# A change to a kernel

A Trainium2 kernel in Tile for eight cores. Each change is traced through the code before it is run; then its result is given, and at the end why.

## The inputs

From the reference program:

~~~python
D_MODEL = 2048
BATCH = 1
SEQ = 256
DEPTH = 1
GRID_W = 64
CTX_LEN = 256
EPS = 1e-6
MLA_HEADS = 8
MLA_NOPE = 128
MLA_ROPE = 64
MLA_V = 128
MLA_Q_RANK = 512
MLA_KV_RANK = 512
MLA_SCALE = (MLA_NOPE + MLA_ROPE) ** -0.5
ROPE_BASE = 10000.0
NA_HEADS = 4
NA_HEAD_DIM = 128
NA_KH = 8
NA_KW = 16
NA_SCALE = NA_HEAD_DIM ** -0.5
FN_GROUPS = 4
FN_CH = 128
MLA_WIDTH = MLA_HEADS * MLA_V
NA_WIDTH = NA_HEADS * NA_HEAD_DIM
FN_WIDTH = FN_GROUPS * FN_CH
MIX_WIDTH = MLA_WIDTH + NA_WIDTH + FN_WIDTH
IN_SPLITS = (MLA_Q_RANK, MLA_KV_RANK, MLA_ROPE, NA_WIDTH, NA_WIDTH, NA_WIDTH, FN_WIDTH)
IN_COLS = sum(IN_SPLITS)
D_FF = 5632
CONV_W = 3
Q_BLOCK = 128
kernel_name = 'hybrid_mla_natten_fnet_convffn_prefix'
_drawn_inputs = setup_float32
def setup_float32(seed: int = 0) -> dict:
    key = jax.random.key(0)
    ks = jax.random.split(key, 24)
    D = D_MODEL
    def nrm(k, shape, scale):
        return jax.random.normal(k, shape, jnp.float32) * scale
    return {
        'x': nrm(ks[0], (BATCH, SEQ, D), 1.0),
        'c': nrm(ks[1], (BATCH, D), 1.0),
        'ctx': nrm(ks[2], (BATCH, CTX_LEN, D), 1.0),
        'c_ctx': nrm(ks[3], (D,), 1.0),
        'w_mod': nrm(ks[4], (DEPTH, D, 6 * D), D ** -0.5),
        'b_mod': nrm(ks[5], (DEPTH, 6 * D), 0.02),
        'g_attn': 1.0 + nrm(ks[6], (DEPTH, D), 0.02),
        'g_ffn': 1.0 + nrm(ks[7], (DEPTH, D), 0.02),
        'w_in': nrm(ks[8], (DEPTH, D, IN_COLS), D ** -0.5),
        'g_q': 1.0 + nrm(ks[9], (DEPTH, MLA_Q_RANK), 0.02),
        'w_uq': nrm(ks[10], (DEPTH, MLA_Q_RANK, MLA_HEADS * (MLA_NOPE + MLA_ROPE)), MLA_Q_RANK ** -0.5),
        'g_kv': 1.0 + nrm(ks[11], (DEPTH, MLA_KV_RANK), 0.02),
        'w_ukv': nrm(ks[12], (DEPTH, MLA_KV_RANK, MLA_HEADS * (MLA_NOPE + MLA_V)), MLA_KV_RANK ** -0.5),
        'na_rpb': nrm(ks[13], (DEPTH, NA_HEADS, 2 * NA_KH - 1, 2 * NA_KW - 1), 0.1),
        'w_fnet': nrm(ks[14], (DEPTH, FN_GROUPS, FN_CH, FN_CH), FN_CH ** -0.5),
        'w_out': nrm(ks[15], (DEPTH, MIX_WIDTH, D), MIX_WIDTH ** -0.5),
        'w_up': nrm(ks[16], (DEPTH, D, 2 * D_FF), D ** -0.5),
        'conv_w': nrm(ks[17], (DEPTH, CONV_W, 2 * D_FF), CONV_W ** -0.5),
        'conv_b': nrm(ks[18], (DEPTH, 2 * D_FF), 0.02),
        'w_down': nrm(ks[19], (DEPTH, D_FF, D), D_FF ** -0.5),
        'g_final': 1.0 + nrm(ks[20], (D,), 0.02),
    }
def setup_float32(seed=0):
    import zlib
    import numpy as np
    out = dict(_drawn_inputs(seed))
    spreads = {}
    factors = {'g_attn': 8.0,
     'g_ffn': 3.832,
     'g_q': 8.0,
     'g_kv': 8.0,
     'na_rpb': 8.0,
     'conv_b': 4.87,
     'g_final': 2.891}
    for name, (base, spread) in spreads.items():
        noise = np.random.default_rng([zlib.crc32(name.encode()), seed]).standard_normal(out[name].shape)
        drawn = base * np.exp(spread * noise) if base else spread * noise
        out[name] = __import__('jax').numpy.asarray(drawn.astype(out[name].dtype))
    for name, factor in factors.items():
        out[name] = (out[name] * factor).astype(out[name].dtype)
    return out
def setup_inputs():
    return {k: jnp.asarray(v).astype(jnp.bfloat16) for k, v in setup_float32(0).items()}
~~~

## The kernel

This version passes the check below. Parts that the changes do not touch are left out, as marked.

~~~python
import math
import numpy as np
import ml_dtypes
import concourse.bass as bass
from concourse import mybir
from concourse.kernels.custom_comms.operand import DstId, remote_transfer
from concourse.libnrt import PhysicalAddress, get_dma_mask_from_physical, logical_to_physical_core_id
BF = mybir.dt.bfloat16
F32 = mybir.dt.float32
HF = mybir.dt.float16
U16 = mybir.dt.uint16
ACT = mybir.ActivationFunctionType
OP = mybir.AluOpType
AX = mybir.AxisListType
EPS = 1e-6
MLA_SCALE = (128 + 64) ** -0.5
NA_SCALE = 128 ** -0.5
CORES = ("core_a", "core_b", "hbm")
GROUPS = [list(range(8))]
NEG = -1e30
def input_shard_spec():
    return {
        "x": (None, None, CORES),
        "ctx": (None, None, CORES),
        "w_out": (None, None, CORES),
        "w_down": (None, None, CORES),
        "w_ukv": (None, None, CORES),
    }
def _constants():
# ... lines 30 to 36 left out
    big = np.concatenate([np.cos(ang), np.sin(ang), mask[::-1]], 1)
# ... lines 38 to 40 left out
    C = (np.cos(a2) * s).reshape(2, 128, 2, 128)
    S = (-np.sin(a2) * s).reshape(2, 128, 2, 128)
# ... lines 43 to 53 left out
def kernel(tc, ins, outs):
    nc = tc.nc
    out = outs[0]
    c_big, c_dft, c_rope = _constants()
    t_big = nc.inline_tensor(c_big, name="c_big")
    t_dft = nc.inline_tensor(c_dft, name="c_dft")
    t_rope = nc.inline_tensor(c_rope, name="c_rope")
    V, A, T, G, SP = nc.vector, nc.scalar, nc.tensor, nc.gpsimd, nc.sync
    sync_dep = mybir.DependencyInfo(mybir.DependencyClass.Sync, mybir.DependencyReason.DATA)
    with tc.sbuf_pool(name="ov", bufs=1) as ov, tc.sbuf_pool(name="wt", bufs=1) as wp, tc.sbuf_pool(name="sb", bufs=1) as sb, \
            tc.psum_pool(name="ps", bufs=8) as pp, \
            tc.manual_schedule(engines={mybir.EngineType.PE, mybir.EngineType.DVE, mybir.EngineType.Activation, mybir.EngineType.SP, mybir.EngineType.Pool}):
        def psum(dt=F32):
            return pp.tile([128, 512 if dt == F32 else 1024], dt, tag="bank", name="bank")
        def st(shape, dt, name):
            return sb.tile(shape, dt, name=name)
        stream = []
        def wdma(out_ap, in_ap, after=None, ahead=1150000):
            d = SP.dma_start(out=out_ap, in_=in_ap)
            if after is not None:
                tc.add_manual_dep(d.ins, after.ins.name, sync_dep, reason="exchange first")
            run = in_ap.shape[-1] * 2
            size = 2 * math.prod(in_ap.shape) * (1 if run >= 512 else 2)
            total = 0
            for prev, n in reversed(stream):
                total += n
                if total >= ahead:
                    tc.add_manual_dep(d.ins, prev.ins.name, sync_dep, reason="stream depth")
                    break
            stream.append((d, size))
            return d
        dummy = st([128, 1], F32, "dummy")
        V.memset(dummy[:], 0.0)
        def preload(func, in_ap):
            A.activation(out=dummy[0:in_ap.shape[0], :], in_=in_ap, func=func, scale=0.0)
        pid = SP.partition_id()
        head = pid // 2
        half = pid % 2
        preload(ACT.Silu, dummy[:])
        xc = ov.tile([128, 4, 256], BF, name="xc", offset=72 * 1024)
        A.dma_start(out=xc[:, 0:2, :], in_=ins["x"][0].rearrange("(t p) c -> p t c", p=128))
        A.dma_start(out=xc[:, 2:4, :], in_=ins["ctx"][0].rearrange("(t p) c -> p t c", p=128))
        cc_raw = st([128, 2, 16], BF, "cc_raw")
        A.dma_start(out=cc_raw[:, 0, :], in_=ins["c"][0].rearrange("(p k) -> p k", p=128))
        A.dma_start(out=cc_raw[:, 1, :], in_=ins["c_ctx"].rearrange("(p k) -> p k", p=128))
        big = st([128, 320], BF, "big")
        eye = st([128, 512], BF, "eye")
        V.memset(eye[:], 0.0)
        for i, (base, ch) in enumerate(((0, 1), (-127, 1))):
            e = eye[:, i * 128:i * 128 + 128]
            G.affine_select(out=e, in_=e, compare_op=OP.not_equal, fill=1.0, base=base, pattern=[[-1 if i == 0 else 1, 128]], channel_multiplier=ch)
        og = ov.tile([128, 8, 256], HF, name="og", offset=0)
        nfg = ov.tile([128, 2, 8, 128], HF, name="nfg", offset=4 * 1024)
        cg = ov.tile([128, 8, 2, 256], HF, name="cg", offset=8 * 1024)
        cst = st([128, 8, 2], F32, "cst")
        sst = st([128, 8, 4], F32, "sst")
        hT = ov.tile([128, 2, 8, 256], HF, name="hT", offset=16 * 1024 + 256)
        krq = st([128, 8, 4, 8], HF, "krq")
        krg = st([128, 8, 4, 8], HF, "krg")
        xg = st([128, 8, 516], BF, "xg")
        xsg = st([128, 8, 6], U16, "xsg")
        kvbA = ov.tile([128, 2, 512], HF, name="kvbA", offset=48 * 1024 + 256)
        kvbB = ov.tile([128, 384], HF, name="kvbB", offset=50 * 1024 + 256)
        def open_block(bufs, n):
            cm = tc.collective(replica_groups=GROUPS, shared_outs=bufs, sems=n)
            return cm, cm.__enter__()
        def bcast(cc, i, dst, src, repeat):
            cc.remote_dma_broadcast_einops(dst, src, remote_sem=cc.sems[i], repeat=repeat)
            cc.wait_inc(cc.sems[i], 16, acquire=[dst])
        def sends(cc, *steps):
            for arm in tc.SwitchCoreId([mybir.EngineType.Pool]):
                r = arm.logical % 8
                for i, plan, far, near in steps:
                    free, transfers, todo = 0xFFFF, [], []
                    for d, dst, src in plan(r):
                        to = logical_to_physical_core_id(arm.logical - r + d, arm.node_id_4, trn_type="TRN2")
                        mask = get_dma_mask_from_physical(int(arm) % 128, to)
                        todo.append((bin(mask).count("1"), mask, PhysicalAddress.from_phys(to, node_id=arm.node_id_4), dst, src))
                    for n, mask, pa, dst, src in sorted(todo, key=lambda e: e[0]):
                        mine = 0
                        for e in [e for e in range(16) if mask & free & 1 << e][:near if n == 16 else far]:
                            mine |= 1 << e
                        free &= ~mine
                        assert bin(mine).count("1") == (near if n == 16 else far)
                        transfers.append(remote_transfer(dst_ids=[DstId(rid=pa.rid, pnc=pa.pnc)], dma_engine_mask=mine,
                                                         remote_sem=cc.sems[i].sem, src=src, dst=dst))
                    if transfers:
                        cc.remote_dma_fused(transfers)
        blk1, cc1 = open_block([og[:], nfg[:], cg[:], cst[:], sst[:], hT[:], krq[:], krg[:], xg[:], xsg[:], kvbA[:], kvbB[:]], 14)
        prm = st([112, 128], BF, "prm")
        G.dma_start(out=prm[0:96, :], in_=ins["b_mod"][0].rearrange("(k p) -> k p", p=128))
        G.dma_start(out=prm[96:112, :], in_=ins["g_attn"][0].rearrange("(k p) -> k p", p=128))
        prm3 = st([24, 128], BF, "prm3")
        G.dma_start(out=prm3[0:4, :], in_=ins["g_q"][0].rearrange("(k p) -> k p", p=128))
        G.dma_start(out=prm3[4:8, :], in_=ins["g_kv"][0].rearrange("(k p) -> k p", p=128))
        G.dma_start(out=prm3[8:24, :], in_=ins["g_ffn"][0].rearrange("(k p) -> k p", p=128))
        ident, flip = eye[:, 0:128], eye[:, 128:256]
        cosc, sinc, maskc = big[:, 0:128], big[:, 128:256], big[:, 256:320]
        vpid = V.partition_id()
        vhalf = vpid % 2
        thalf = T.partition_id() % 2
        wm = ins["w_mod"][0].rearrange("(p k) (ch c) -> p k ch c", p=128, ch=6)
        wmod = {}
        for ch in (0, 1):
            wmod[ch] = ov.tile([128, 16, 256], BF, name=f"wmod{ch}", offset=(56 + 8 * ch) * 1024)
        for ch in (2, 4, 3, 5):
            wmod[ch] = wp.tile([128, 16, 256], BF, name=f"wmod{ch}", tag="wmodl", bufs=3)
        def ld_mod(ch, after=None, part=(0, 1), n=2, ahead=1150000):
            for kh in part:
                ks = slice(kh * 16 // n, (kh + 1) * 16 // n)
                wdma(wmod[ch][:, ks], wm[:, ks, ch, bass.ds(pid * 256, 256)], after=after, ahead=ahead)
        ld_mod(1)
        ld_mod(0)
        wi = ins["w_in"][0].rearrange("(k p) c -> p k c", p=128)
        def w_in_tile(name, off, col, n=256):
            w = ov.tile([128, 16, n], BF, name=name, offset=off)
            def half_load(kh, after=None):
                wdma(w[:, kh * 8:kh * 8 + 8, :], wi[:, kh * 8:kh * 8 + 8, col], after=after)
            return w, half_load
        w_low, ld_low = w_in_tile("w_low", 24 * 1024 + 256, bass.ds(head * 256, 256))
        w_a, ld_a = w_in_tile("w_a", 32 * 1024 + 256, bass.ds(pid // 4 * 256 + head % 2 * 512 + 1600, 256))
        w_b, ld_b = w_in_tile("w_b", 40 * 1024 + 256, bass.ds(pid // 4 * 256 + head % 2 * 1536 + 1088, 256))
        w_kro = st([128, 2, 64], BF, "w_kro")
        rope = st([128, 2, 2, 64], HF, "rope")
        ld_low(0)
        wdma(w_kro[:], ins["w_in"][0][bass.ds(pid * 256, 256), 1024:1088].rearrange("(t p) c -> p t c", p=128))
        wdma(rope[:].rearrange("p a b c -> p (a b c)"), t_rope[:, :])
        ld_low(1)
        sqd = ov.tile([128, 4, 256], BF, name="sqd", offset=78 * 1024)
        ssp = st([128, 4], F32, "ssp")
        for tt in (0, 1):
            V.scalar_tensor_tensor(out=sqd[:, tt], in0=xc[:, tt], scalar=1.0, in1=xc[:, tt], op0=OP.mult, op1=OP.mult,
                                   accum_out=ssp[:, tt:tt + 1])
        for tt in (2, 3):
# ... lines 188 to 204 left out
        V.memset(epsb[:], EPS)
        def rsqrt_mean(dst, ss, n, shape, name):
            sq_ = st(shape, F32, name + "_sq")
            A.activation(out=sq_[:], in_=ss, func=ACT.Sqrt, bias=epsb[0:shape[0], :], scale=1.0 / n)
            V.reciprocal(out=dst, in_=sq_[:])
        bcast(cc1, 0, sst[:], ssp[:], "R p f -> S p R f")
        w_uq = wp.tile([128, 4, 256], BF, name="w_uq")
        w_ukv = wp.tile([128, 4, 256], BF, name="w_ukv")
        def mod_cols(p, chs):
            for ch in chs:
                for t in range(2):
                    i = (ch * 2 + t) * 2
                    for k in range(16):
                        T.matmul(p[:, i:i + 2], lhsT=wmod[ch][:, k, t * 128:t * 128 + 128], rhs=cs[:, k, :],
                                 start=k == 0, stop=k == 15)
# ... lines 220 to 223 left out
        def mod0(kh):
            for t in range(2):
                for k in range(kh * 8, kh * 8 + 8):
                    T.matmul(pm0[t][:, 0:2], lhsT=wmod[0][:, k, t * 128:t * 128 + 128], rhs=cs[:, k, :], start=k == 0, stop=k == 15)
        ss0 = st([128, 4], F32, "ss0")
        V.tensor_reduce(out=ss0[:], in_=sst[:].rearrange("p s t -> p t s"), axis=AX.X, op=OP.add)
        rs0 = st([128, 4], F32, "rs0")
        rsqrt_mean(rs0[:], ss0[:], 2048, [128, 4], "rs0")
# ... lines 232 to 237 left out
        xn = ov.tile([128, 4, 256], HF, name="xn", offset=74 * 1024)
        for tt in range(4):
            V.tensor_scalar(out=xn[:, tt], in0=xc[:, tt], scalar1=rs0[:, tt:tt + 1], scalar2=None, op0=OP.mult)
        for v in range(2):
            for t in range(2):
# ... lines 243 to 245 left out
        V.tensor_copy(prmT[:], pt[:, 0:112])
        V.tensor_copy(bown[:], prmT[:, 0:96].rearrange("p (ch k) -> p ch k", ch=6)[:, :, bass.ds(vpid * 2, 2)])
        V.tensor_copy(gao[:], prmT[:, bass.ds(vpid * 2 + 96, 2)])
        m1 = st([128, 2, 2, 2], F32, "m1")
        A1 = st([128, 2, 2], F32, "A1")
        V.tensor_tensor(out=m1[:, 1], in0=pm1[:, 4:8].rearrange("p (t v) -> p t v", t=2),
                        in1=bown[:, 1, :].unsqueeze(2).to_broadcast([128, 2, 2]), op=OP.add)
        V.scalar_tensor_tensor(out=A1[:], in0=m1[:, 1], scalar=1.0, in1=gao[:].unsqueeze(2).to_broadcast([128, 2, 2]),
                               op0=OP.add, op1=OP.mult)
        mod0(1)
        pxr = psum(BF)
# ... lines 257 to 260 left out
        for t in range(2):
            V.tensor_scalar(out=m1[:, 0, t], in0=pm0[t][:, 0:2], scalar1=bown[:, 0, t:t + 1], scalar2=None, op0=OP.add)
        hown = ov.tile([128, 2, 8, 256], HF, name="hown", offset=76 * 1024)
        for t in range(2):
            V.tensor_scalar(out=hown[:, t, 0], in0=pxt[0][:, t * 256:t * 256 + 256], scalar1=A1[:, t, 0:1],
                            scalar2=m1[:, 0, t, 0:1], op0=OP.mult, op1=OP.add)
            A.activation(out=hown[:, t, 1], in_=pxt[1][:, t * 256:t * 256 + 256], func=ACT.Identity,
                         scale=A1[:, t, 1:2], bias=m1[:, 0, t, 1:2])
            for v in range(2):
                hi = V.tensor_copy(hown[:, t, 2 + v:8:2], hown[:, t, v].unsqueeze(1).to_broadcast([128, 3, 256]))
            cc1.remote_dma_broadcast_einops(hT[:, t], hown[:, t], remote_sem=cc1.sems[1 + t], rearrange="R p S f -> S p R f")
            cc1.wait_inc(cc1.sems[1 + t], 16, acquire=[hT[:, t]])
        A.copy(out=xsT[:].rearrange("p t c -> p (t c)"), in_=pxr[:, 0:512])
        def h_all(k):
            return hT[:, k % 2, k // 2, :]
        KS = list(range(0, 16, 2)) + list(range(1, 16, 2))
        wdma(w_ukv[:], ins["w_ukv"][0].rearrange("(k p) c -> p k c", p=128), after=hi)
        wdma(w_uq[:], ins["w_uq"][0].rearrange("(k p) c -> p k c", p=128)[:, :, bass.ds(head * 384 + half * 128, 256)])
        w_fn = st([128, 128], BF, "w_fn")
        dft = st([128, 2, 2, 128], BF, "dft")
        nabr = st([128, 157], BF, "nabr")
        rpb = ins["na_rpb"].rearrange("d h a b -> (d h a b)")
        for q in range(2):
            o = rpb[bass.ds(head * 465 - half * 62 + (6 + q) * 31 - 48, 64)]
            SP.dma_start(out=nabr[q * 64:q * 64 + 64], in_=bass.AP(tensor=o.tensor, offset=o.offset, ap=[[1, 64], [1, 157]]))
        wdma(big[:], t_big[:, :])
        ld_a(0)
        wdma(w_fn[:], ins["w_fnet"][0].rearrange("g c d -> (g c) d")[bass.ds(head * 128, 128), :])
        T.transpose(pt[:, 128:152], prm3[:], ident[0:24, 0:24])
        prmT3 = st([128, 24], F32, "prmT3")
        V.tensor_copy(prmT3[:], pt[:, 128:152])
        gown = st([128, 2], F32, "gown")
        V.tensor_copy(gown[:], prmT3[:, bass.ds(vpid // 2 * 2, 2)])
        gfo = st([128, 2], F32, "gfo")
        V.tensor_copy(gfo[:], prmT3[:, bass.ds(vpid * 2 + 8, 2)])
        pw = psum()
        def warm(n):
            for _ in range(n):
                T.matmul(pw[:], lhsT=ident, rhs=eye[:], start=True, stop=True)
        warm(5)
        def rope_nat(dst, pv, tab, t1, t2):
            V.tensor_tensor(out=t1, in0=pv, in1=tab[0], op=OP.mult)
            sv, rv, tv = [z.rearrange("p t (a b c) -> p t a b c", a=2, b=2) for z in (pv, tab[1], t2)]
            for b in range(2):
                V.tensor_tensor(out=tv[:, :, :, b, :], in0=sv[:, :, :, 1 - b, :], in1=rv[:, :, :, b, :], op=OP.mult)
            if dst is not None:
                V.tensor_tensor(out=dst, in0=t1, in1=t2, op=OP.add)
        pkr = psum()
        for tt in range(4):
            for t in range(2):
                T.matmul(pkr[:, tt * 64:tt * 64 + 64], lhsT=hown[:, t, tt // 2, tt % 2 * 128:tt % 2 * 128 + 128], rhs=w_kro[:, t, :],
                         start=t == 0, stop=t == 1)
        krp = st([128, 8, 4, 8], HF, "krp")
        kt1 = st([128, 2, 2, 64], F32, "kt1")
        pkv = pkr[:, 0:256].rearrange("p (t c) -> p t c", t=4)
        rope_nat(None, pkv[:, 0:2], (rope[:, 0], rope[:, 1]), kt1[:, 0], kt1[:, 1])
        krpv = krp[:].rearrange("p s t d -> p t s d")
        V.tensor_tensor(out=krpv[:, 0:2], in0=kt1[:, 0].rearrange("p t (s d) -> p t s d", s=8),
                        in1=kt1[:, 1].rearrange("p t (s d) -> p t s d", s=8), op=OP.add)
        V.tensor_copy(krpv[:, 2:4], pkv[:, 2:4].rearrange("p t (s d) -> p t s d", s=8))
        cc1.remote_dma_broadcast_einops(krq[:].rearrange("p s t d -> p s (t d)"), krp[:].rearrange("p s t d -> p s (t d)"),
                                        remote_sem=cc1.sems[13], rearrange="R p S f -> S p R f")
        cc1.wait_inc(cc1.sems[13], 16, acquire=[krq[:]])
        warm(2)
        pl = [psum(), psum()]
        for k in KS:
            for m in range(2):
                T.matmul(pl[m][:, 0:256], lhsT=w_low[:, k, m * 128:m * 128 + 128], rhs=h_all(k), start=k == KS[0], stop=k == KS[-1])
        low = st([128, 2, 256], HF, "low")
        lst = st([128, 2], F32, "lst")
        V.tensor_scalar(out=low[:, 0], in0=pl[0][:, 0:256], scalar1=gown[:, 0:1], scalar2=None, op0=OP.mult)
        A.mul(out=low[:, 1], in_=pl[1][:, 0:256], mul=gown[:, 1:2])
        lowsq = st([128, 2, 256], HF, "lowsq")
# ... lines 334 to 336 left out
        with nc.allow_low_precision("sum of eight"):
            V.tensor_reduce(out=krs[:], in_=krq[:].rearrange("p r t d -> p (t d) r"), axis=AX.X, op=OP.add)
        bcast(cc1, 4, krg[:].rearrange("p r t d -> p r (t d)"), krs[:], "R p f -> S p R f")
        bcast(cc1, 3, cg[:], low[:], "R p m f -> S p R m f")
        warm(4)
        pst = psum()
        for tt in range(2):
            for m in range(2):
                T.matmul(pst[:, tt:tt + 1], lhsT=lowsq[:, m, tt * 128:tt * 128 + 128], rhs=onesh[:, 0:1], start=m == 0, stop=m == 1)
        lowi = V.tensor_copy(lst[:], pst[:, 0:2])
        bcast(cc1, 9, cst[:], lst[:], "R p f -> S p R f")
        gpid = G.partition_id()
        prm2 = st([88, 64], BF, "prm2")
        for r0, src in ((0, ins["conv_w"][0]), (66, ins["conv_b"])):
            n = src.shape[0]
            for g in range(2):
                for v in range(n):
                    G.dma_start(out=prm2[r0 + v * 22 + g * 11:r0 + v * 22 + g * 11 + 11, :],
                                 in_=src[v, bass.ds(gpid * 704 + g * 5632, 704)].rearrange("(k p) -> k p", p=64))
        gfr = st([1, 256], BF, "gfr")
        G.dma_start(out=gfr[:], in_=ins["g_final"].rearrange("(a c) -> a c", a=1)[:, bass.ds(gpid * 256, 256)])
        nab = st([128, 4, 64], BF, "nab")
        rows = nabr[:]
        rows = bass.AP(tensor=rows.tensor, offset=rows.offset, ap=[rows.ap[0], [31, 4], [1, 64]])
        V.scalar_tensor_tensor(out=nab[:], in0=rows, scalar=1.0 / NA_SCALE, in1=maskc.unsqueeze(1).to_broadcast([128, 4, 64]),
                               op0=OP.mult, op1=OP.add)
        ld_a(1, after=lowi)
        ld_b(0)
        ld_b(1)
        w_out = ov.tile([128, 16, 256], BF, name="w_out", offset=101 * 1024)
        wo = ins["w_out"][0].rearrange("(k p) c -> p k c", p=128)
        for kh in range(2):
            wdma(w_out[:, kh * 8:kh * 8 + 8], wo[:, kh * 8:kh * 8 + 8])
        wu = ins["w_up"][0].rearrange("(k p) c -> p k c", p=128)
        w_up = ov.tile([128, 16, 1408], BF, name="w_up", offset=56 * 1024)
        def ld_up(gv, c0, cn, n, after=None, part=None, ahead=1150000):
            for kh in part or range(n):
                ks = slice(kh, 16, n)
                wdma(w_up[:, ks, gv * 704 + c0:gv * 704 + c0 + cn],
                     wu[:, ks, bass.ds(pid * 704 + gv * 5632 + c0, cn)], after=after, ahead=ahead)
        pa = psum()
        def a_mm(lo, hi_):
            for k in range(lo, hi_):
                for m in range(2):
                    T.matmul(pa[:, m * 256:m * 256 + 256], lhsT=w_a[:, k, m * 128:m * 128 + 128], rhs=h_all(k), start=k + m == 0, stop=k + m == 16)
        warm(3)
        a_mm(0, 8)
        krn = st([128, 4, 64], HF, "krn")
        V.tensor_copy(krn[:].rearrange("p t (s d) -> p t s d", s=8), krg[:].rearrange("p s t d -> p t s d"))
        pk2 = psum(HF)
        for h in range(2):
            T.transpose(pk2[:, h * 128:h * 128 + 128], krn[:, 2 * h:2 * h + 2, :].rearrange("p t f -> p (t f)"), identh[:])
        for q in range(2):
            pr = slice(q * 64, q * 64 + 64)
            V.tensor_copy(krT[pr].rearrange("p (h q c) -> p h q c", h=2, q=2)[:, :, q, :],
                          pk2[pr, 0:256].rearrange("p (h c) -> p h c", h=2))
        na_kT, vT, na_qT, fT = kvbA[:, 0, :], kvbA[:, 1, :], kvbB[:, 0:128], kvbB[:, 128:384]
        ssq = st([128, 6], F32, "ssq")
        V.tensor_reduce(out=ssq[:, 0:2], in_=cst[:, 0:4:2, :].rearrange("p s t -> p t s"), axis=AX.X, op=OP.add)
        V.tensor_reduce(out=ssq[:, 2:6].rearrange("p (v t) -> p v t", v=2), in_=cst[:, 4:8, :].rearrange("p (i v) t -> p v t i", v=2), axis=AX.X, op=OP.add)
        rqk = st([128, 6], F32, "rqk")
        rsqrt_mean(rqk[:], ssq[:], 512, [128, 6], "rqk")
        sq_sc = st([128, 2], F32, "sq_sc")
        V.tensor_scalar(out=sq_sc[:], in0=rqk[:, 0:2], scalar1=MLA_SCALE, scalar2=None, op0=OP.mult)
        last = {}
        def softmax_m(ps_in, scale_ap, scale_f, name):
            mx = st([128, 1], F32, name + "mx")
            last.setdefault("max", V.tensor_reduce(out=mx[:], in_=ps_in, axis=AX.X, op=OP.max))
            nb = st([128, 1], F32, name + "nb")
            if scale_ap is not None:
                V.tensor_scalar(out=nb[:], in0=mx[:], scalar1=scale_ap, scalar2=-1.0, op0=OP.mult, op1=OP.mult)
            else:
                V.tensor_scalar(out=nb[:], in0=mx[:], scalar1=-scale_f, scalar2=None, op0=OP.mult)
            return nb
        def softmax_e(ps_in, scale_ap, scale_f, name, nb):
            e = sb.tile([128, 512], HF, name="sme", tag="sme", bufs=3)
            l = st([128, 1], F32, name + "l")
            last["exp"] = A.activation(out=e[:], in_=ps_in, func=ACT.Exp, scale=scale_ap if scale_ap is not None else scale_f, bias=nb[:], accum_out=l[:])
            return e, l, name
        def softmax_a(*a):
            return softmax_e(*a, softmax_m(*a))
        def softmax_b(e, l, name):
            rl = st([128, 1], F32, name + "rl")
            V.reciprocal(out=rl[:], in_=l[:])
            pn = sb.tile([128, 512], HF, name="smp", tag="smp", bufs=2)
            last["p"] = V.tensor_scalar(out=pn[:], in0=e[:], scalar1=rl[:], scalar2=None, op0=OP.mult)
            return pn
        def p_transpose(pn, dstT):
            ptp = psum(HF)
            for kt in range(4):
                T.transpose(ptp[:, kt * 128:kt * 128 + 128], pn[:, kt * 128:kt * 128 + 128], identh[:])
            return lambda: V.tensor_copy(dstT, ptp[:, 0:512].rearrange("p (k c) -> p k c", k=4))
        kvn = st([128, 4, 256], HF, "kvn")
        for tp in range(2):
            p = psum()
            pv = p[:].rearrange("p (t c) -> p t c", t=2)
            for ti in range(2):
                tt = tp * 2 + ti
                for k in range(4):
                    T.matmul(pv[:, ti, :], lhsT=cg[:, 4 + k // 2 * 2 + tp, k % 2, ti * 128:ti * 128 + 128], rhs=w_ukv[:, k, :],
                             start=k == 0, stop=k == 3)
            for ti in range(2):
# ... lines 439 to 442 left out
        for tt in range(2):
            for k in range(4):
                T.matmul(pv[:, tt, 0:192], lhsT=cg[:, k // 2 * 2, k % 2, tt * 128:tt * 128 + 128], rhs=w_uq[:, k, bass.ds(thalf * 64, 192)],
                         start=k == 0, stop=k == 3)
        ptk = psum(HF)
# ... lines 448 to 456 left out
        rope_nat(None, pv[:, :, 128:192], (rope[:, 0], rope[:, 1]), qt1[:], qt2[:])
        V.tensor_tensor(out=qn[:, :, 128:256].rearrange("p t (d c) -> p t d c", d=2), in0=qt1[:].unsqueeze(2).to_broadcast([128, 2, 2, 64]),
                        in1=qt2[:].unsqueeze(2).to_broadcast([128, 2, 2, 64]), op=OP.add)
        a_mm(8, 12)
        ptq = psum(HF)
# ... lines 462 to 468 left out
        p = psum()
        T.matmul(p[:, 0:128], lhsT=cosc, rhs=w_fn[:], start=True, stop=True)
        T.matmul(p[:, 128:256], lhsT=sinc, rhs=w_fn[:], start=True, stop=True)
        gfn = st([128, 256], HF, "gfn")
        A.copy(out=gfn[:], in_=p[:, 0:256])
        a_mm(12, 16)
        kvs = st([128, 512], HF, "kvs")
        A.copy(out=kvs[:], in_=pa[:])
        def kv_plan(r):
            return [(r // 4 * 4 + 2 * m + q, kvbA[:, r // 2 % 2, r % 2 * 256:r % 2 * 256 + 256], kvs[:, m * 256:m * 256 + 256])
                    for m in range(2) for q in range(2)]
        sends(cc1, (10, kv_plan, 0, 4))
        cc1.wait_inc(cc1.sems[10], 16, acquire=[kvbA[:]])
        pms = []
        for tt in range(2):
            p = psum()
            T.matmul(p[:], lhsT=qT[:, tt * 128:tt * 128 + 128], rhs=kT[:], start=True, stop=False)
            T.matmul(p[:], lhsT=qrT[:, tt * 128:tt * 128 + 128], rhs=krT[:], start=False, stop=True)
            pms.append(p)
        pqf = [psum(), psum()]
        for k in range(16):
            for m in range(2):
                T.matmul(pqf[m][:, 0:256], lhsT=w_b[:, k, m * 128:m * 128 + 128], rhs=h_all(k), start=k == 0, stop=k == 15)
        mla_m = [softmax_m(pms[tt][:], sq_sc[:, tt:tt + 1], None, f"mla{tt}") for tt in range(2)]
        mla_s = [softmax_e(pms[tt][:], sq_sc[:, tt:tt + 1], None, f"mla{tt}", mla_m[tt]) for tt in range(2)]
        ld_mod(2, after=last["max"], part=(0,), n=4)
        wdma(dft[:].rearrange("p a b c -> p (a b c)"), t_dft.rearrange("h p f -> (h p) f")[bass.ds(half * 128, 128), :])
        ld_mod(2, part=(1,), n=4)
        ld_mod(2, after=last["exp"], part=(2, 3), n=4)
        ld_mod(4, part=(0,), n=8)
        mp = [softmax_b(*mla_s[tt]) for tt in range(2)]
        pT = st([128, 4, 256], HF, "pT")
        qfs = st([128, 512], HF, "qfs")
        A.copy(out=qfs[:, 0:256], in_=pqf[0][:, 0:256])
        kb = V.tensor_copy(qfs[:, 256:512], pqf[1][:, 0:256])
        def qf_plan(r):
            if r % 2:
                return []
            return [(r // 4 * 4 + 2 * m + q, *((kvbB[:, 0:128], qfs[:, m * 256 + q * 128:m * 256 + q * 128 + 128]) if r // 2 % 2 == 0 else
                                               (kvbB[:, 128:384], qfs[:, m * 256:m * 256 + 256])))
                    for m in range(2) for q in range(2)]
        sends(cc1, (11, qf_plan, 0, 4))
        cc1.wait_inc(cc1.sems[11], 8, acquire=[kvbB[:]])
        ld_mod(4, after=kb, part=(1, 2), n=8)
        cps = [p_transpose(mp[tt], pT[:, :, tt * 128:tt * 128 + 128]) for tt in range(2)]
        ptv = psum(HF)
        for t4 in range(4):
            T.transpose(ptv[:, t4 * 128:t4 * 128 + 128], vT[:, t4 * 128:t4 * 128 + 128], identh[:])
        po = psum()
        omsg = st([128, 256], HF, "omsg")
        for tt in range(2):
            cps[tt]()
            for kt in range(4):
                T.matmul(po[:, tt * 128:tt * 128 + 128], lhsT=kvn[:, kt, 128:256], rhs=pT[:, kt, tt * 128:tt * 128 + 128],
                         start=kt == 0, stop=kt == 3)
        oi = A.copy(out=omsg[:], in_=po[:, 0:256])
        bcast(cc1, 6, og[:], omsg[:], "R p f -> S p R f")
        ld_mod(4, after=oi, part=(3,), n=8)
        ld_mod(4, part=(2, 3), n=4)
        pn = psum()
        T.matmul(pn[:, 0:256], lhsT=flip, rhs=nab[:].rearrange("p a k -> p (a k)"), start=True, stop=False)
        T.matmul(pn[:, 0:256], lhsT=na_qT, rhs=na_kT[:, 0:256], start=False, stop=True)
        T.matmul(pn[:, 256:512], lhsT=na_qT, rhs=na_kT[:, 256:512], start=True, stop=True)
        p = psum()
        for lb in range(2):
            T.matmul(p[:, lb * 256:lb * 256 + 256], lhsT=fT[:, lb * 128:lb * 128 + 128], rhs=gfn[:], start=True, stop=True)
        pm2 = psum()
        na_m = softmax_m(pn[:], None, NA_SCALE, "na")
        na_s = softmax_e(pn[:], None, NA_SCALE, "na", na_m)
        na_v = st([128, 4, 128], HF, "na_v")
        V.tensor_copy(na_v[:].rearrange("p a b -> p (a b)"), ptv[:, 0:512])
        Hf = st([128, 2, 2, 128], HF, "Hf")
        A.copy(out=Hf[:].rearrange("p a b c -> p (a b c)"), in_=p[:])
        na_p = softmax_b(*na_s)
        ld_mod(3, after=last["p"], n=8, part=(0, 1, 2))
        mod_cols(pm2, (2,))
        p = psum(BF)
# ... lines 546 to 553 left out
        cws = st([128, 11], F32, "cws")
        V.tensor_tensor(out=cws[:], in0=cvp[:, 0], in1=cvp[:, 1], op=OP.add)
        V.tensor_tensor(out=cws[:], in0=cws[:], in1=cvp[:, 2], op=OP.add)
        p = psum()
        gfb = st([128, 256], F32, "gfb")
        T.matmul(p[:, 0:256], lhsT=onesb[0:1, :], rhs=gfr[:], start=True, stop=True)
        A.copy(out=gfb[:], in_=p[:, 0:256])
        warm(4)
        npT = st([128, 4, 128], HF, "npT")
        p_transpose(na_p, npT[:])()
        po2 = psum()
        for i, (lb, c) in enumerate([(0, 0), (1, 0), (0, 1), (1, 1)]):
            T.matmul(po2[:, 128:256], lhsT=Hf[:, lb, c, :], rhs=dft[:, c, lb, :], start=i == 0, stop=i == 3)
        for kt in range(4):
            T.matmul(po2[:, 0:128], lhsT=na_v[:, kt, :], rhs=npT[:, kt, :], start=kt == 0, stop=kt == 3)
        nfmsg = st([128, 2, 128], HF, "nfmsg")
        ni = V.tensor_copy(nfmsg[:].rearrange("p a b -> p (a b)"), po2[:, 0:256])
        bcast(cc1, 5, nfg[:], nfmsg[:], "R p a f -> S p a R f")
        ld_mod(3, after=ni, n=8, part=(3,))
        ld_mod(3, n=4, part=(2, 3))
        ld_up(0, 0, 256, 4, part=(0,))
# ... lines 575 to 593 left out
        V.tensor_tensor(out=m2[:, 0:2], in0=pm2v[:, 0:2], in1=bown[:, 2, :], op=OP.add)
        V.tensor_tensor(out=m2[:, 4:6], in0=pm2v[:, 4:6], in1=bown[:, 4, :], op=OP.add)
        V.scalar_tensor_tensor(out=A2[:], in0=m2[:, 4:6], scalar=1.0, in1=gfo[:], op0=OP.add, op1=OP.mult)
# ... lines 597 to 619 left out
        ld_up(0, 0, 256, 4, after=xi, part=(2,))
        ld_up(0, 0, 256, 4, after=xf, part=(1, 3))
# ... lines 622 to 629 left out
        w_dn = ov.tile([128, 5, 8, 256], BF, name="w_dn", offset=24 * 1024)
        w_dh = ov.tile([64, 8, 256], BF, name="w_dh", offset=44 * 1024)
        ld_mod(5, ahead=2200000)
        def ld_dn(j, after=None):
            if j == 5:
                wdma(w_dh[:], wd[:, 640:704, :].rearrange("s p c -> p s c"), after=after, ahead=3000000)
                return
            for h in range(2):
                wdma(w_dn[:, j, 4 * h:4 * h + 4], wd[4 * h:4 * h + 4, j * 128:j * 128 + 128, :].rearrange("s p c -> p s c"),
                     after=after, ahead=1050000 if j < 3 else 3000000)
# ... lines 640 to 642 left out
        V.tensor_reduce(out=ss1[:], in_=xgst.rearrange("p s t -> p t s"), axis=AX.X, op=OP.add)
# ... lines 644 to 652 left out
        V.tensor_tensor(out=dgs[:, 1], in0=dgv, in1=dgs[:, 0], op=OP.subtract)
        blk1.__exit__(None, None, None)
        w_mix = ov.tile([128, 16, 128], BF, name="w_mix", offset=48 * 1024)
        actg = ov.tile([128, 5, 8, 256], BF, name="actg", offset=0 * 1024)
        actm = ov.tile([64, 8, 256], BF, name="actm", offset=20 * 1024)
        ygt = [ov.tile([128, 8, 256], BF, name=f"yg{tt}", offset=101 * 1024 + tt * 4096) for tt in range(2)]
# ... lines 659 to 674 left out
        def up_a(j, p):
            P = sb.tile([128, 258], F32, name="P", tag="P", bufs=3)
            bb = sb.tile([128, 1], F32, name="bb", tag="bb", bufs=3)
            V.scalar_tensor_tensor(out=bb[:], in0=p[:, 256:257], scalar=cws[:, j:j + 1], in1=cvp[:, 3, j:j + 1], op0=OP.mult, op1=OP.add)
            V.tensor_tensor(out=P[:, 1:257], in0=p[:, 0:256], in1=rsb[:], op=OP.mult)
            A.mul(out=P[:, 0:258:257], in_=p[:, 256:257].to_broadcast([128, 2]), mul=-1.0)
            u = sb.tile([128, 256], F32, name="u", tag="u", bufs=6)
            A.activation(out=u[:], in_=P[:, 1:257], func=ACT.Identity, scale=cvp[:, 1, j:j + 1], bias=bb[:])
            return P, u
        def up_b(j, P, u):
# ... lines 685 to 687 left out
            if j < 5 or j == 10:
                sg = ov.tile([128, 256], F32, name=f"sg{j}", offset=(52 + {4: 0, 10: 1}.get(j, j)) * 1024)
# ... lines 690 to 696 left out
        def gate(j, sg, vv, n):
            if j < 5:
                am = sb.tile([128, 256], BF, name="am", tag="am", bufs=3)
                m = (V if j >= 2 else G).tensor_tensor(out=am[:], in0=sg[:], in1=vv, op=OP.mult)
                if j == 0:
                    tc.add_manual_dep(m.ins, last_up.ins.name, sync_dep, reason="weights first")
# ... lines 703 to 717 left out
        def stage_a():
            jj, p = pend.pop(0)
            mid.append((jj, *up_a(jj, p)))
# ... lines 721 to 755 left out
        V.tensor_tensor(out=gt2[:], in0=pm3[:, 20:24].rearrange("p (a b) -> p a b", b=2)[:, :, 0], in1=bown[:, 5, :], op=OP.add)
# ... lines 757 to 763 left out
        V.tensor_tensor(out=dg2s[:, 1], in0=dgv, in1=dg2s[:, 0], op=OP.subtract)
        preload(ACT.Sqrt, us[9][:, 0:1])
        def down_mms(pd, tt, j):
            for s in range(8):
                if j < 5:
                    l, r = actg[:, j, s, tt * 128:tt * 128 + 128], w_dn[:, j, s, :]
                else:
                    l, r = actm[:, s, tt * 128:tt * 128 + 128], w_dh[:, s, :]
                T.matmul(pd[:, 0:256], lhsT=l, rhs=r, start=(j == 0 and s == 0), stop=(j == 4 and s == 7))
        yo = ov.tile([128, 2, 2048], BF, name="yo", offset=64 * 1024)
        rs2 = {}
        def finish(pd, tt):
            x2 = ov.tile([128, 256], F32, name=f"x2{tt}", offset=72 * 1024 + tt * 1024)
            yf = ov.tile([128, 256], F32, name=f"yf{tt}", offset=78 * 1024 + tt * 1024)
            ymsg = ov.tile([128, 256], BF, name=f"ymsg{tt}", offset=74 * 1024 + tt * 1024)
            x2q = ov.tile([128, 256], BF, name=f"x2q{tt}", offset=81 * 1024 + tt * 512)
            x2s = st([128, 1], F32, f"x2s{tt}")
            V.tensor_tensor(out=yf[:], in0=pd[:, 0:256], in1=gt2b[:], op=OP.mult)
            V.tensor_tensor(out=x2[:], in0=yf[:], in1=x1n[:, tt], op=OP.add)
            V.tensor_tensor(out=ymsg[:], in0=x2[:], in1=gfb[:], op=OP.mult)
            A.activation(out=x2q[:], in_=x2[:], func=ACT.Square, accum_out=x2s[:])
            bcast(cc2, 8 + tt, ysg[:, tt], x2s[:], "R p f -> S p R f")
            bcast(cc2, 6 + tt, ygt[tt][:], ymsg[:], "R p f -> S p R f")
        def stat(tt):
            ss2 = st([128, 1], F32, f"ss2{tt}")
            V.tensor_reduce(out=ss2[:], in_=ysg[:, tt].rearrange("p s t -> p t s"), axis=AX.X, op=OP.add)
            rs2[tt] = st([128, 1], F32, f"rs2{tt}")
            rsqrt_mean(rs2[tt][:], ss2[:], 2048, [128, 1], f"rs2{tt}")
        def store(tt):
            yov = yo[:, tt].rearrange("p (r c) -> p r c", r=8)
            A.mul(out=yov[:, 6:8], in_=ygt[tt][:, 6:8], mul=rs2[tt][:])
            for lo in (0, 2, 4):
                V.tensor_scalar(out=yov[:, lo:lo + 2], in0=ygt[tt][:, lo:lo + 2], scalar1=rs2[tt][:], scalar2=None, op0=OP.mult)
            for lo, hi_ in ((0, 2), (2, 4), (4, 8)):
                SP.dma_start(out=out[0, tt * 128:tt * 128 + 128, lo * 256:hi_ * 256], in_=yo[:, tt, lo * 256:hi_ * 256])
# ... lines 799 to 820 left out
~~~

## The check

Each version is built for the chip and then run in the instruction-level simulator with its race detector on. The run must end, and the outputs must be finite and agree with the reference within bounds. A version can fail by a data race, a semaphore race, a deadlock, NaN or inf, wrong values, a read of memory that it has not written, or a refusal by the build. The simulator fills memory that was never written with NaN and refuses most reads of bytes that still belong to an earlier tile. Tile gives a tile its slot at its first write; tiles of one tag take their slots in the order in which the code first writes them, while other ready work may be reordered; a deadlock over slots is found when the kernel is built.

## Change 1, to the kernel above

~~~diff
--- before.py
+++ after.py
@@ -107,13 +107,13 @@
         cg = ov.tile([128, 8, 2, 256], HF, name="cg", offset=8 * 1024)
         cst = st([128, 8, 2], F32, "cst")
         sst = st([128, 8, 4], F32, "sst")
-        hT = ov.tile([128, 2, 8, 256], HF, name="hT", offset=16 * 1024 + 256)
+        hT = ov.tile([128, 3, 8, 256], HF, name="hT", offset=16 * 1024 + 256)
         krq = st([128, 8, 4, 8], HF, "krq")
         krg = st([128, 8, 4, 8], HF, "krg")
         xg = st([128, 8, 516], BF, "xg")
         xsg = st([128, 8, 6], U16, "xsg")
         kvbA = ov.tile([128, 2, 512], HF, name="kvbA", offset=48 * 1024 + 256)
-        kvbB = ov.tile([128, 384], HF, name="kvbB", offset=50 * 1024 + 256)
+        kvbB = ov.tile([128, 2, 384], HF, name="kvbB", offset=50 * 1024 + 256)
         def open_block(bufs, n):
             cm = tc.collective(replica_groups=GROUPS, shared_outs=bufs, sems=n)
             return cm, cm.__enter__()
@@ -123,7 +123,7 @@
         def sends(cc, *steps):
             for arm in tc.SwitchCoreId([mybir.EngineType.Pool]):
                 r = arm.logical % 8
-                for i, plan, far, near in steps:
+                for i, plan, far, near, *arrive in steps:
                     free, transfers, todo = 0xFFFF, [], []
                     for d, dst, src in plan(r):
                         to = logical_to_physical_core_id(arm.logical - r + d, arm.node_id_4, trn_type="TRN2")
@@ -139,7 +139,9 @@
                                                          remote_sem=cc.sems[i].sem, src=src, dst=dst))
                     if transfers:
                         cc.remote_dma_fused(transfers)
-        blk1, cc1 = open_block([og[:], nfg[:], cg[:], cst[:], sst[:], hT[:], krq[:], krg[:], xg[:], xsg[:], kvbA[:], kvbB[:]], 14)
+                    for inc, dst in arrive[0](r) if arrive else ():
+                        cc.wait_inc(cc.sems[i], inc, acquire=[dst])
+        blk1, cc1 = open_block([og[:], nfg[:], cg[:], cst[:], sst[:], hT[:], krq[:], krg[:], xg[:], xsg[:], kvbA[:], kvbB[:]], 15)
         prm = st([112, 128], BF, "prm")
         G.dma_start(out=prm[0:96, :], in_=ins["b_mod"][0].rearrange("(k p) -> k p", p=128))
         G.dma_start(out=prm[96:112, :], in_=ins["g_attn"][0].rearrange("(k p) -> k p", p=128))
@@ -170,9 +172,10 @@
             def half_load(kh, after=None):
                 wdma(w[:, kh * 8:kh * 8 + 8, :], wi[:, kh * 8:kh * 8 + 8, col], after=after)
             return w, half_load
-        w_low, ld_low = w_in_tile("w_low", 24 * 1024 + 256, bass.ds(head * 256, 256))
-        w_a, ld_a = w_in_tile("w_a", 32 * 1024 + 256, bass.ds(pid // 4 * 256 + head % 2 * 512 + 1600, 256))
-        w_b, ld_b = w_in_tile("w_b", 40 * 1024 + 256, bass.ds(pid // 4 * 256 + head % 2 * 1536 + 1088, 256))
+        w_low, ld_low = w_in_tile("w_low", 28 * 1024 + 256, bass.ds(head * 256, 256))
+        w_a, ld_a = w_in_tile("w_a", 36 * 1024 + 256, bass.ds(pid // 4 * 256 + head % 2 * 512 + 1600, 256))
+        w_b = ov.tile([128, 8, 256], BF, name="w_b", offset=44 * 1024 + 256)
+        wit = ins["w_in"][0].rearrange("(s t p) c -> p s t c", t=2, p=128)[:, :, bass.ds(1 - half, 1), bass.ds(pid // 4 * 256 + head % 2 * 1536 + 1088, 256)]
         w_kro = st([128, 2, 64], BF, "w_kro")
         rope = st([128, 2, 2, 64], HF, "rope")
         ld_low(0)
@@ -283,9 +286,7 @@
         for q in range(2):
             o = rpb[bass.ds(head * 465 - half * 62 + (6 + q) * 31 - 48, 64)]
             SP.dma_start(out=nabr[q * 64:q * 64 + 64], in_=bass.AP(tensor=o.tensor, offset=o.offset, ap=[[1, 64], [1, 157]]))
-        wdma(big[:], t_big[:, :])
         ld_a(0)
-        wdma(w_fn[:], ins["w_fnet"][0].rearrange("g c d -> (g c) d")[bass.ds(head * 128, 128), :])
         T.transpose(pt[:, 128:152], prm3[:], ident[0:24, 0:24])
         prmT3 = st([128, 24], F32, "prmT3")
         V.tensor_copy(prmT3[:], pt[:, 128:152])
@@ -321,6 +322,8 @@
         cc1.remote_dma_broadcast_einops(krq[:].rearrange("p s t d -> p s (t d)"), krp[:].rearrange("p s t d -> p s (t d)"),
                                         remote_sem=cc1.sems[13], rearrange="R p S f -> S p R f")
         cc1.wait_inc(cc1.sems[13], 16, acquire=[krq[:]])
+        sends(cc1, (14, lambda r: [(d, hT[:, 2, r], hown[:, 0, 0]) for d in (1, 3, 5, 7)], 4, 4,
+                    lambda r: [(32, hT[:, 2])] if r % 2 else []))
         warm(2)
         pl = [psum(), psum()]
         for k in KS:
@@ -360,9 +363,10 @@
         rows = bass.AP(tensor=rows.tensor, offset=rows.offset, ap=[rows.ap[0], [31, 4], [1, 64]])
         V.scalar_tensor_tensor(out=nab[:], in0=rows, scalar=1.0 / NA_SCALE, in1=maskc.unsqueeze(1).to_broadcast([128, 4, 64]),
                                op0=OP.mult, op1=OP.add)
-        ld_a(1, after=lowi)
-        ld_b(0)
-        ld_b(1)
+        wdma(big[:], t_big[:, :], after=lowi)
+        ld_a(1)
+        wdma(w_b[:], wit[:, :, 0])
+        wdma(w_fn[:], ins["w_fnet"][0].rearrange("g c d -> (g c) d")[bass.ds(head * 128, 128), :])
         w_out = ov.tile([128, 16, 256], BF, name="w_out", offset=101 * 1024)
         wo = ins["w_out"][0].rearrange("(k p) c -> p k c", p=128)
         for kh in range(2):
@@ -390,7 +394,7 @@
             pr = slice(q * 64, q * 64 + 64)
             V.tensor_copy(krT[pr].rearrange("p (h q c) -> p h q c", h=2, q=2)[:, :, q, :],
                           pk2[pr, 0:256].rearrange("p (h c) -> p h c", h=2))
-        na_kT, vT, na_qT, fT = kvbA[:, 0, :], kvbA[:, 1, :], kvbB[:, 0:128], kvbB[:, 128:384]
+        na_kT, vT = kvbA[:, 0, :], kvbA[:, 1, :]
         ssq = st([128, 6], F32, "ssq")
         V.tensor_reduce(out=ssq[:, 0:2], in_=cst[:, 0:4:2, :].rearrange("p s t -> p t s"), axis=AX.X, op=OP.add)
         V.tensor_reduce(out=ssq[:, 2:6].rearrange("p (v t) -> p v t", v=2), in_=cst[:, 4:8, :].rearrange("p (i v) t -> p v t i", v=2), axis=AX.X, op=OP.add)
@@ -486,9 +490,9 @@
             T.matmul(p[:], lhsT=qrT[:, tt * 128:tt * 128 + 128], rhs=krT[:], start=False, stop=True)
             pms.append(p)
         pqf = [psum(), psum()]
-        for k in range(16):
+        for k in range(8):
             for m in range(2):
-                T.matmul(pqf[m][:, 0:256], lhsT=w_b[:, k, m * 128:m * 128 + 128], rhs=h_all(k), start=k == 0, stop=k == 15)
+                T.matmul(pqf[m][:, 0:256], lhsT=w_b[:, k, m * 128:m * 128 + 128], rhs=hT[:, bass.ds(thalf + 1, 1), k, :], start=k == 0, stop=k == 7)
         mla_m = [softmax_m(pms[tt][:], sq_sc[:, tt:tt + 1], None, f"mla{tt}") for tt in range(2)]
         mla_s = [softmax_e(pms[tt][:], sq_sc[:, tt:tt + 1], None, f"mla{tt}", mla_m[tt]) for tt in range(2)]
         ld_mod(2, after=last["max"], part=(0,), n=4)
@@ -502,13 +506,11 @@
         A.copy(out=qfs[:, 0:256], in_=pqf[0][:, 0:256])
         kb = V.tensor_copy(qfs[:, 256:512], pqf[1][:, 0:256])
         def qf_plan(r):
-            if r % 2:
-                return []
-            return [(r // 4 * 4 + 2 * m + q, *((kvbB[:, 0:128], qfs[:, m * 256 + q * 128:m * 256 + q * 128 + 128]) if r // 2 % 2 == 0 else
-                                               (kvbB[:, 128:384], qfs[:, m * 256:m * 256 + 256])))
+            return [(r // 4 * 4 + 2 * m + q, *((kvbB[:, r % 2, 0:128], qfs[:, m * 256 + q * 128:m * 256 + q * 128 + 128]) if r // 2 % 2 == 0 else
+                                               (kvbB[:, r % 2, 128:384], qfs[:, m * 256:m * 256 + 256])))
                     for m in range(2) for q in range(2)]
         sends(cc1, (11, qf_plan, 0, 4))
-        cc1.wait_inc(cc1.sems[11], 8, acquire=[kvbB[:]])
+        cc1.wait_inc(cc1.sems[11], 16, acquire=[kvbB[:]])
         ld_mod(4, after=kb, part=(1, 2), n=8)
         cps = [p_transpose(mp[tt], pT[:, :, tt * 128:tt * 128 + 128]) for tt in range(2)]
         ptv = psum(HF)
@@ -527,11 +529,14 @@
         ld_mod(4, part=(2, 3), n=4)
         pn = psum()
         T.matmul(pn[:, 0:256], lhsT=flip, rhs=nab[:].rearrange("p a k -> p (a k)"), start=True, stop=False)
-        T.matmul(pn[:, 0:256], lhsT=na_qT, rhs=na_kT[:, 0:256], start=False, stop=True)
-        T.matmul(pn[:, 256:512], lhsT=na_qT, rhs=na_kT[:, 256:512], start=True, stop=True)
+        for i in range(2):
+            T.matmul(pn[:, 0:256], lhsT=kvbB[:, i, 0:128], rhs=na_kT[:, 0:256], start=False, stop=i == 1)
+        for i in range(2):
+            T.matmul(pn[:, 256:512], lhsT=kvbB[:, i, 0:128], rhs=na_kT[:, 256:512], start=i == 0, stop=i == 1)
         p = psum()
         for lb in range(2):
-            T.matmul(p[:, lb * 256:lb * 256 + 256], lhsT=fT[:, lb * 128:lb * 128 + 128], rhs=gfn[:], start=True, stop=True)
+            for i in range(2):
+                T.matmul(p[:, lb * 256:lb * 256 + 256], lhsT=kvbB[:, i, 128 + lb * 128:256 + lb * 128], rhs=gfn[:], start=i == 0, stop=i == 1)
         pm2 = psum()
         na_m = softmax_m(pn[:], None, NA_SCALE, "na")
         na_s = softmax_e(pn[:], None, NA_SCALE, "na", na_m)
~~~

### Trace

1. The diff, hunk by hunk.
 - `hT` goes from 2 to 3 planes; `kvbB` goes from `[128, 384]` to `[128, 2, 384]`.
 - `sends` accepts an optional `arrive` and emits `cc.wait_inc` inside the per-core arm; `open_block` asks for 15 semaphores.
 - `w_low` and `w_a` move up 4 KiB; `w_b` becomes `[128, 8, 256]` at 44 KiB + 256; `wit` is a new DRAM view of `w_in`.
 - The loads of `big` and `w_fn` leave the early part of the SP stream.
 - A new send on semaphore 14 copies `hown[:, 0, 0]` to odd cores, into `hT[:, 2, r]`.
 - After the `nab` instruction, the SP stream becomes `big` (after `lowi`), `ld_a(1)`, `w_b`, `w_fn`.
 - The names `na_qT` and `fT` go.
 - The `pqf` loop has 8 trips, with plane `thalf + 1` of `hT`.
 - `qf_plan` sends from all ranks, and the semaphore 11 wait rises from 8 to 16.
 - The `pn` and FNet matmuls accumulate over the two halves of `kvbB`.

2. Space in `ov`. `hT` takes 3·8·256·2 = 12288 bytes, from 16K+256 to 28K+256. `w_low` takes 8192 bytes to 36K+256, `w_a` runs to 44K+256, and `w_b` takes 8·256·2 = 4096 bytes to 48K+256, where `kvbA` starts. `kvbA` ends at 50K+256. `kvbB` takes 1536 bytes and ends at 51K+768, below the first `sg` at 52K. No two of these overlap.

3. Later tenants. `w_dn` covers 24K to 44K, so it now lies over plane 2 of `hT`. Its base already lay over the last 256 bytes of the two-plane `hT`. Does a remote write land after `w_dn` is loaded? On an odd core the 32-count wait precedes the `pqf` read of the plane, and the load must follow that read as a write-after-read. On an even core nothing is sent to plane 2. The `ld_dn` calls are in omitted lines.

4. Semaphore 14. The plan is `for d in (1, 3, 5, 7)` with `4, 4`, so every rank sends four transfers of 4 engines each, 16 engines in all. Calibration comes from semaphore 10: four senders of 4 engines each meet a wait of 16, so each transfer adds 4. An odd core receives 8 · 4 = 32, which equals `(32, hT[:, 2])`. An even core receives nothing and has no wait. The engine masks for far cores come from a library function that is not printed, so the `assert` on four free engines cannot be worked out here.

5. Could the wait inside the arm hang? The arm is opened for Pool only. Each rank's own sends precede its wait and need only `hown`, which is written before semaphore 13's broadcast. No rank's send on 14 needs another rank's arrival on 14. No cycle is visible.

6. Semaphore 11. Receiver d gets from all four ranks of its group of four, since m and q range over all four destinations. That gives 4 · 4 = 16, which matches the new wait. Ranks 0 and 1 fill `kvbB[:, 0, 0:128]` and `kvbB[:, 1, 0:128]`; ranks 2 and 3 fill columns 128:384 of the two halves. Every byte of `kvbB` is written once.

7. Arithmetic of the split. `hown[:, t, 0]` is the x row and `hown[:, t, 1]` the ctx row; slots 2 to 7 repeat them alternately, so even destinations hold x. Plane 1 on an even core is therefore x, channels s·256 + 128 + p. Plane 2 on an odd core is x, channels s·256 + p. `wit` picks t = `1 - half`: 1 on even, 0 on odd. For k = 0, k = 4 and k = 7 the weight row block matches sender s = k in both cases. The column base uses `pid // 4` and `head % 2`, which are equal within a pair. The two partials add up to the old 16-block sum, and everything downstream up to the accumulating matmuls is linear.

8. The `pn` group. The flip matmul has `start=True` on columns 0:256. Then i = 0 and i = 1 accumulate, the last with `stop`. Only after that does columns 256:512 get `start=True`. The Trainium skill's PSUM page says such a start clears bits over the whole bank, not the data, and the first group is already complete. The second group's i = 1 finds its own bits set and adds. In the FNet loop lb = 0 is complete before lb = 1 starts, so both halves hold.

9. `rhs=hT[:, bass.ds(thalf + 1, 1), k, :]` has shape `[128, 1, 256]` against an output of `[128, 256]`. Both have 256 free elements and the unit dimension adds no step. Whether the builder wants equal rank is not printed; this remains a small doubt.

10. The moved loads. `w_fn` is first read in `T.matmul(p[:, 0:128], lhsT=cosc, rhs=w_fn[:], ...)`, well after its new load. `cosc` and `sinc` are read there as well, also after the new load of `big`. Does any other reader of `big` come earlier? `maskc` is `big[:, 256:320]`, and it is read by `V.scalar_tensor_tensor(out=nab[:], in0=rows, ..., in1=maskc.unsqueeze(1).to_broadcast([128, 4, 64]), ...)`.

11. Position of that read. In the hunk, the `nab` instruction is unchanged context, and `wdma(big[:], t_big[:, :], after=lowi)` is added on the line below it. The old load, `wdma(big[:], t_big[:, :])` before `ld_a(0)`, is removed. In code order the VectorE read of `big[:, 256:320]` now precedes the only printed write of `big`. Dependencies are recorded in code order, so the read gets no wait on this DMA. Instead the DMA becomes a later writer, ordered behind the read.

12. Could something rescue it? The load, as a later writer, is ordered behind the read, so `nab` is not moved past it. Nothing printed memsets `big`. Lines 188 to 204 are omitted, but the kernel loaded `big` in the line now removed, and a second load there would have no purpose. `big` is a tile of a one-buffer pool that takes its slot at its first write, so at the `nab` read it has not been written at all. The mask bytes are unwritten memory: NaN fill, or a refused read.

13. Consequence if the read were allowed: NaN in `in1` gives NaN in `nab`, which goes through the flip matmul into `pn[:, 0:256]`, the softmax and the output. The unwritten read comes first, on every core and every schedule.

14. Weighing. The semaphore counts, layout and split-sum arithmetic hold. The far engine masks and the operand rank are open but only possible faults. The read of `maskc` before `big` is loaded is certain from the printed lines. The forecast is a failure by a read of memory that was never written, with NaN as the form it would take if it were let through.

Verdict before the run: it reads memory that it has not written, or goes out of bounds (chance of passing: 4 in 100).

### Result

The version read memory that it had not written, or went out of bounds.

~~~text
concourse.bass_interp.WorkerFailure: Worker process crashed during simulation: 1 (exit code 1), 3 (exit code 1), 4 (exit code 1), 5 (exit code 1), 6 (exit code 1), 7 (exit code 1)
Worker 1 raised RuntimeError: Attempt to read data for sbuf tensor big_119 (id: 9) accessed memory that's uninitialized
(The other workers' errors are in this exception's `raised`, and on stderr.)
~~~

## Trying a fix

Steps 10 to 12 found this fault. The refused `big` tile is the one whose columns 256:320 feed `maskc` in the `nab` instruction, one line above `wdma(big[:], t_big[:, :], after=lowi)`. A repair has to put that load before the read, keeping it behind `lowi`.

~~~diff
--- before.py
+++ after.py
@@ -362,7 +362,7 @@
         rows = nabr[:]
         rows = bass.AP(tensor=rows.tensor, offset=rows.offset, ap=[rows.ap[0], [31, 4], [1, 64]])
+        wdma(big[:], t_big[:, :], after=lowi)
         V.scalar_tensor_tensor(out=nab[:], in0=rows, scalar=1.0 / NA_SCALE, in1=maskc.unsqueeze(1).to_broadcast([128, 4, 64]),
                                op0=OP.mult, op1=OP.add)
-        wdma(big[:], t_big[:, :], after=lowi)
         ld_a(1)
         wdma(w_b[:], wit[:, :, 0])
~~~

The read of `maskc` now follows the write of `big` in code order and waits for it. The load waits for `lowi`, which precedes `nab` on VectorE, so no cycle arises, and the SP order is unchanged. `cosc`, `sinc` and `w_fn` are still read after their loads. The counts 32 and 16 and the `ov` layout recount correctly. The remaining risk is a fault in the exchange on semaphore 14 or the dynamic plane read, which the early stop may have hidden. Chance of passing: 86 in 100.

The patched version passed the check.

The pass confirms that loading `big` ahead of the `maskc` read cures the fault, and that the changed exchange holds in the simulator; the patched version was not run on a chip. VectorE, in code order, now holds everything below `nab` until the load, itself held behind `lowi`, has landed. Moving the `nab` block down, for example below `sq_sc`, would cure it too.

## Why change 1 failed

The deciding rule, that a read depends only on writes coded before it, is how the code is traced; the refusal of unwritten memory is the check's own rule. Before the change, the load stood ahead of `ld_a(0)` and so ahead of the read.

A chip would likely be harmed too (not run): nothing makes VectorE wait, so the mask would be whatever bytes lay there, and they enter the attention scores.

The trace in hindsight. The forecast was right, and by the real cause: steps 10 and 11 decided it.

Step 5 is false where it takes `cc.wait_inc` for a wait that Pool runs in the arm: the call executes nothing there and only declares a count; it is later accesses to `hT[:, 2]` that wait for 32. The no-hang finding stands. Step 4's "has no wait" for an even core holds only inside the arm: the `pqf` read comes after the arms join, where an access waits for the largest count over the arms, and the join pads an even core up to it.

Recounted and holding: `hT` 12288 bytes, `w_b` to 48K+256, `kvbB` to 51K+768, 8 · 4 = 32, 4 · 4 = 16.

The patched version settles step 4's engine masks and step 9's operand rank, as it keeps both. No second fault showed. Step 12's claim that lines 188 to 204 hold no other load was a guess; the message supports it, since a load there would have written `big` before the read.

To carry over. When a write of a tile, such as a DMA load, is moved later in the code, list every reader of every slice alias of that tile (here `cosc`, `sinc`, `maskc`) and check that each one that needs its data still stands below the write in code order.
